# Reworking the tail of the FFN down-projection: finer-grained deferred work, earlier residual loads for the first two row tiles, and a pre-filled output with accumulating stores

A Trainium2 kernel in Tile, reviewed for correctness before it was run.

## The reference

~~~python
import math
import jax, jax.numpy as jnp
from jax import lax
import numpy as np
D_MODEL = 1024
BATCH = 1
SEQ = 256
DEPTH = 1
DEC_BATCH = 1
DEC_SEQ = 256
PAST_LEN = 128
RET_HEADS = 4
RET_QK_DIM = 128
RET_V_DIM = 256
RET_QK_W = RET_HEADS * RET_QK_DIM
RET_V_W = RET_HEADS * RET_V_DIM
RET_CHUNK = 128
MLA_HEADS = 8
MLA_NOPE = 128
MLA_ROPE = 64
MLA_V = 128
Q_LORA = 256
KV_LORA = 128
MLA_QK = MLA_NOPE + MLA_ROPE
MLA_V_W = MLA_HEADS * MLA_V
Q_BLOCK = 128
IN_SPLITS = (RET_QK_W, RET_QK_W, RET_V_W, RET_V_W, Q_LORA, KV_LORA, MLA_ROPE, D_MODEL, D_MODEL)
IN_WIDTH = sum(IN_SPLITS)
D_FF = 2816
CONV_W = 3
ROPE_THETA = 10000.0
LN_EPS = 1e-5
RMS_EPS = 1e-6
DEEPNORM_ALPHA = (2.0 * DEPTH) ** 0.25
DEEPNORM_BETA = (8.0 * DEPTH) ** -0.25
kernel_name = "hybrid_retention_mla_convffn_encoder"
def _layernorm(x):
    xf = x.astype(jnp.float32)
    mu = jnp.mean(xf, axis=-1, keepdims=True)
    xc = xf - mu
    var = jnp.mean(xc * xc, axis=-1, keepdims=True)
    return (xc * lax.rsqrt(var + LN_EPS)).astype(x.dtype)
def _rmsnorm(x, g):
    xf = x.astype(jnp.float32)
    y = xf * lax.rsqrt(jnp.mean(xf * xf, axis=-1, keepdims=True) + RMS_EPS)
    return y.astype(x.dtype) * g
def _rope_tables(seq, dim):
    inv = 1.0 / (ROPE_THETA ** (jnp.arange(0, dim, 2, dtype=jnp.float32) / dim))
    ang = jnp.arange(seq, dtype=jnp.float32)[:, None] * inv[None, :]
    return jnp.cos(ang), jnp.sin(ang)
def _apply_rope(x, cos, sin):
    extra = x.ndim - 3
    c = cos.reshape(cos.shape[0], *([1] * extra), cos.shape[-1])
    s = sin.reshape(sin.shape[0], *([1] * extra), sin.shape[-1])
    xf = x.astype(jnp.float32)
    x1, x2 = jnp.split(xf, 2, axis=-1)
    return jnp.concatenate([x1 * c - x2 * s, x2 * c + x1 * s], axis=-1).astype(x.dtype)
def _retention_one_direction(q, k, v, log_gamma, strict):
    B, S, H, DK = q.shape
    DV = v.shape[-1]
    C = RET_CHUNK
    N = S // C
    qc = q.reshape(B, N, C, H, DK)
    kc = k.reshape(B, N, C, H, DK)
    vc = v.reshape(B, N, C, H, DV)
    idx = jnp.arange(C, dtype=jnp.float32)
    diff = idx[:, None] - idx[None, :]
    keep = (diff > 0) if strict else (diff >= 0)
    decay = jnp.where(keep[None], jnp.exp(log_gamma[:, None, None] * jnp.maximum(diff, 0.0)[None]), 0.0)
    scores = jnp.einsum('bnqhd,bnkhd->bnhqk', qc, kc) * decay[None, None]
    intra = jnp.einsum('bnhqk,bnkhe->bnqhe', scores, vc)
    q_decay = jnp.exp(log_gamma[None, :] * (idx[:, None] + 1.0))
    k_decay = jnp.exp(log_gamma[None, :] * (C - 1.0 - idx)[:, None])
    chunk_decay = jnp.exp(log_gamma * C)
    kv_chunk = jnp.einsum('bnchd,bnche->nbhde', kc * k_decay[None, None, :, :, None], vc)
    def step(state, kv_n):
        return chunk_decay[None, :, None, None] * state + kv_n, state
    _, states = lax.scan(step, jnp.zeros((B, H, DK, DV), jnp.float32), kv_chunk)
    cross = jnp.einsum('bnchd,nbhde->bnche', qc * q_decay[None, None, :, :, None], states)
    return (intra + cross).reshape(B, S, H, DV)
def _bidirectional_retention(q, k, v, decay_fwd, decay_bwd):
    dt = v.dtype
    qf, kf, vf = q.astype(jnp.float32), k.astype(jnp.float32), v.astype(jnp.float32)
    lg_f = jnp.log(jax.nn.sigmoid(decay_fwd.astype(jnp.float32)))
    lg_b = jnp.log(jax.nn.sigmoid(decay_bwd.astype(jnp.float32)))
    o_f = _retention_one_direction(qf, kf, vf, lg_f, False)
    o_b = jnp.flip(_retention_one_direction(jnp.flip(qf, 1), jnp.flip(kf, 1), jnp.flip(vf, 1), lg_b, True), 1)
    return (o_f + o_b).astype(dt)
def _mla_attention(q_nope, q_rope, k_nope, k_rope, v):
    B, S, H, _ = q_nope.shape
    NB = S // Q_BLOCK
    scale = MLA_QK ** -0.5
    def blockify(t):
        return jnp.moveaxis(t.reshape(B, NB, Q_BLOCK, *t.shape[2:]), 1, 0)
    def one_block(args):
        qn, qr = args
        s = jnp.einsum('bqhd,bkhd->bhqk', qn, k_nope) + jnp.einsum('bqhr,bkr->bhqk', qr, k_rope)
        p = jax.nn.softmax(s.astype(jnp.float32) * scale, axis=-1).astype(v.dtype)
        return jnp.einsum('bhqk,bkhe->bqhe', p, v)
    out = lax.map(one_block, (blockify(q_nope), blockify(q_rope)))
    return jnp.moveaxis(out, 0, 1).reshape(B, S, H * MLA_V)
def _dwconv3(a, w, b):
    ap = jnp.pad(a, ((0, 0), (1, 1), (0, 0)))
    return ap[:, :-2] * w[0] + ap[:, 1:-1] * w[1] + ap[:, 2:] * w[2] + b
def _encoder_layer(x, c, w_ada, b_ada, w_in, ret_decay_fwd, ret_decay_bwd, ret_gn_g, w_ret_o,
                   q_norm_g, kv_norm_g, w_uq, w_uk, w_uv, w_mla_o, w_out, ln1_g, ln1_b,
                   w_up, conv_w, conv_b, w_down, ln2_g, ln2_b):
    B, S, D = x.shape
    ada = jax.nn.silu(c) @ w_ada + b_ada
    sh1, sc1, g1, sh2, sc2, g2 = jnp.split(ada[:, None, :], 6, axis=-1)
    cos_r, sin_r = _rope_tables(S, RET_QK_DIM)
    cos_m, sin_m = _rope_tables(S, MLA_ROPE)
    h = _layernorm(x) * (1.0 + sc1) + sh1
    proj = h @ w_in
    offs, acc = [], 0
    for w in IN_SPLITS[:-1]:
        acc += w
        offs.append(acc)
    rq, rk, rv, rg, dq, dkv, kr, gA, gB = jnp.split(proj, offs, axis=-1)
    rq = _apply_rope(rq.reshape(B, S, RET_HEADS, RET_QK_DIM), cos_r, sin_r)
    rk = _apply_rope(rk.reshape(B, S, RET_HEADS, RET_QK_DIM), cos_r, sin_r) * (RET_QK_DIM ** -0.5)
    rv = rv.reshape(B, S, RET_HEADS, RET_V_DIM)
    ro = _bidirectional_retention(rq, rk, rv, ret_decay_fwd, ret_decay_bwd)
    ro = _layernorm(ro).reshape(B, S, RET_V_W) * ret_gn_g
    y_a = (jax.nn.silu(rg) * ro) @ w_ret_o
    cq = _rmsnorm(dq, q_norm_g)
    qm = (cq @ w_uq).reshape(B, S, MLA_HEADS, MLA_QK)
    q_nope, q_rope = qm[..., :MLA_NOPE], _apply_rope(qm[..., MLA_NOPE:], cos_m, sin_m)
    ckv = _rmsnorm(dkv, kv_norm_g)
    k_nope = (ckv @ w_uk).reshape(B, S, MLA_HEADS, MLA_NOPE)
    v_m = (ckv @ w_uv).reshape(B, S, MLA_HEADS, MLA_V)
    k_rope = _apply_rope(kr, cos_m, sin_m)
    y_b = _mla_attention(q_nope, q_rope, k_nope, k_rope, v_m) @ w_mla_o
    merged = jax.nn.sigmoid(gA) * y_a + jax.nn.sigmoid(gB) * y_b
    f = merged @ w_out
    x = _layernorm(DEEPNORM_ALPHA * x + (1.0 + g1) * f) * ln1_g + ln1_b
    h = _layernorm(x) * (1.0 + sc2) + sh2
    a, bgate = jnp.split(h @ w_up, 2, axis=-1)
    a = _dwconv3(a, conv_w, conv_b)
    y = (jax.nn.gelu(a, approximate=False) * bgate) @ w_down
    x = _layernorm(DEEPNORM_ALPHA * x + (1.0 + g2) * y) * ln2_g + ln2_b
    return x
def setup_inputs(seed: int = 0) -> dict:
    key = jax.random.key(seed)
    ks = jax.random.split(key, 32)
    nrm = lambda k, shp, s: jax.random.normal(k, shp, jnp.float32) * s
    L, D = DEPTH, D_MODEL
    base_decay = jnp.log(2.0 ** (5.0 + jnp.arange(RET_HEADS, dtype=jnp.float32)) - 1.0)
    return {
        "x_prompt": nrm(ks[0], (BATCH, SEQ, D), 1.0),
        "x_sample": nrm(ks[1], (DEC_BATCH, DEC_SEQ, D), 1.0),
        "c_prompt": nrm(ks[2], (BATCH, D), 1.0),
        "c_sample": nrm(ks[3], (DEC_BATCH, D), 1.0),
        "w_ada": nrm(ks[4], (L, D, 6 * D), 0.1 * D ** -0.5),
        "b_ada": nrm(ks[5], (L, 6 * D), 0.01),
        "w_in": nrm(ks[6], (L, D, IN_WIDTH), D ** -0.5),
        "ret_decay_fwd": base_decay[None] + nrm(ks[7], (L, RET_HEADS), 0.01),
        "ret_decay_bwd": base_decay[None] + nrm(ks[8], (L, RET_HEADS), 0.01),
        "ret_gn_g": 1.0 + nrm(ks[9], (L, RET_V_W), 0.01),
        "w_ret_o": nrm(ks[10], (L, RET_V_W, D), RET_V_W ** -0.5),
        "q_norm_g": 1.0 + nrm(ks[11], (L, Q_LORA), 0.01),
        "kv_norm_g": 1.0 + nrm(ks[12], (L, KV_LORA), 0.01),
        "w_uq": nrm(ks[13], (L, Q_LORA, MLA_HEADS * MLA_QK), Q_LORA ** -0.5),
        "w_uk": nrm(ks[14], (L, KV_LORA, MLA_HEADS * MLA_NOPE), KV_LORA ** -0.5),
        "w_uv": nrm(ks[15], (L, KV_LORA, MLA_V_W), KV_LORA ** -0.5),
        "w_mla_o": nrm(ks[16], (L, MLA_V_W, D), MLA_V_W ** -0.5),
        "w_out": nrm(ks[17], (L, D, D), DEEPNORM_BETA * D ** -0.5),
        "ln1_g": 1.0 + nrm(ks[18], (L, D), 0.01),
        "ln1_b": nrm(ks[19], (L, D), 0.01),
        "w_up": nrm(ks[20], (L, D, 2 * D_FF), D ** -0.5),
        "conv_w": nrm(ks[21], (L, CONV_W, D_FF), CONV_W ** -0.5),
        "conv_b": nrm(ks[22], (L, D_FF), 0.01),
        "w_down": nrm(ks[23], (L, D_FF, D), DEEPNORM_BETA * D_FF ** -0.5),
        "ln2_g": 1.0 + nrm(ks[24], (L, D), 0.01),
        "ln2_b": nrm(ks[25], (L, D), 0.01),
    }
def reference(x_prompt, x_sample, c_prompt, c_sample, w_ada, b_ada, w_in, ret_decay_fwd, ret_decay_bwd,
              ret_gn_g, w_ret_o, q_norm_g, kv_norm_g, w_uq, w_uk, w_uv, w_mla_o, w_out, ln1_g, ln1_b,
              w_up, conv_w, conv_b, w_down, ln2_g, ln2_b):
    params = (w_ada, b_ada, w_in, ret_decay_fwd, ret_decay_bwd, ret_gn_g, w_ret_o, q_norm_g, kv_norm_g,
              w_uq, w_uk, w_uv, w_mla_o, w_out, ln1_g, ln1_b, w_up, conv_w, conv_b, w_down, ln2_g, ln2_b)
    y_prompt, y_sample = x_prompt, x_sample
    for l in range(DEPTH):
        layer_params = [p[l] for p in params]
        y_prompt = _encoder_layer(y_prompt, c_prompt, *layer_params)
        y_sample = _encoder_layer(y_sample, c_sample, *layer_params)
    return (y_prompt, y_sample)
_first_inputs = setup_inputs
def setup_inputs(seed=0):
    import zlib
    import numpy as np
    out = dict(_first_inputs(seed))
    spreads = {}
    factors = {'b_ada': 5.94,
     'ret_gn_g': 200.0,
     'q_norm_g': 33.517,
     'kv_norm_g': 36.656,
     'ln1_g': 183.349,
     'ln1_b': 180.105,
     'conv_b': 200.0,
     'ln2_g': 186.977,
     'ln2_b': 183.159,
     'w_up': 4.435,
     'conv_w': 5.713,
     'w_down': 4.445}
    for name, (base, spread) in spreads.items():
        noise = np.random.default_rng([zlib.crc32(name.encode()), seed]).standard_normal(out[name].shape)
        drawn = base * np.exp(spread * noise) if base else spread * noise
        out[name] = __import__('jax').numpy.asarray(drawn.astype(out[name].dtype))
    for name, factor in factors.items():
        out[name] = (out[name] * factor).astype(out[name].dtype)
    return out
_narrow_inputs = setup_inputs
def setup_inputs(seed=0):
    out = dict(_narrow_inputs(seed))
    wider = {'ret_gn_g': 5.52, 'ln1_g': 5.34, 'ln1_b': 5.21, 'ln2_g': 6.44, 'ln2_b': 6.44}
    for name, times in wider.items():
        mean = out[name].mean()
        out[name] = (mean + times * (out[name] - mean)).astype(out[name].dtype)
    return out
_drawn_inputs = setup_inputs
def setup_inputs(seed=0):
    import zlib
    import numpy as np
    out = dict(_drawn_inputs(seed))
    spreads = {}
    factors = {}
    for name, (base, spread) in spreads.items():
        noise = np.random.default_rng([zlib.crc32(name.encode()), seed]).standard_normal(out[name].shape)
        drawn = base * np.exp(spread * noise) if base else spread * noise
        out[name] = __import__('jax').numpy.asarray(drawn.astype(out[name].dtype))
    for name, factor in factors.items():
        out[name] = (out[name] * factor).astype(out[name].dtype)
    return out
~~~

## The kernel before

This version passed the check below.

Parts that the change does not touch are left out, as marked.

~~~python
import math
from contextlib import ExitStack
import numpy as np
import concourse.bass as bass
import concourse.tile as tile
from concourse import mybir
from concourse._compat import with_exitstack
F32 = mybir.dt.float32
F32R = mybir.dt.float32r
AF = mybir.ActivationFunctionType
ALU = mybir.AluOpType
AX = mybir.AxisListType
PSUM = bass.MemoryType.PSUM
DRAM = bass.MemoryType.DRAM
PE = mybir.EngineType.PE
FILL_MLA, FILL_RET = 0.46, 7.0
EARLY_GA = 1
NP = 11
WARM_FIRST, WARM_THEN, WARM_FLIP = 9, 16, {1: 5, 3: 2}
IN_ORDER = {PE, mybir.EngineType.Activation, mybir.EngineType.DVE}
D = 1024
S = 256
T = 512
NK = D // 128
HR = 4
HM = 8
DFF = 2816
NF = DFF // 128
OFF_RQ, OFF_RK, OFF_RV, OFF_RG, OFF_DQ, OFF_GA, OFF_GB = 0, 512, 1024, 2048, 3072, 3520, 4544
LATENT = 448
ALPHA = 2.0 ** 0.25
LN_EPS = 1e-5
RMS_EPS = 1e-6
SCALE_M = 192.0 ** -0.5
_CONSTS = {}
# ... lines 36 to 64 left out
_CTAB, _CWHERE = _const_table()
N_CONST = _CTAB.shape[1]
def drain(gen):
    for _ in gen:
        pass
# ... lines 70 to 84 left out
def encoder_kernel(ctx: ExitStack, tc: tile.TileContext, ins, outs):
    nc = tc.nc
    T_BUFS = 72
    cpool = ctx.enter_context(tc.tile_pool(name="cpool", bufs=1))
    tpool = ctx.enter_context(tc.tile_pool(name="tpool", bufs=T_BUFS))
    wpool = ctx.enter_context(tc.tile_pool(name="wpool", bufs=1))
    spool = ctx.enter_context(tc.tile_pool(name="spool", bufs=4))
    pspool = ctx.enter_context(tc.tile_pool(name="pspool", bufs=8, space=PSUM))
    dpool = ctx.enter_context(tc.tile_pool(name="dpool", bufs=1, space=DRAM))
    def t512(dt, name):
        return tpool.tile([128, 512], dt, tag="t", name=name)
    def ps512(name):
        return pspool.tile([128, 512], F32, tag="ps", name=name)
    def small(cols, name):
        return spool.tile([128, cols], F32, tag=f"s{cols}", name=name, bufs=8)
# ... lines 100 to 104 left out
    last_split = []
    def sub(out, a, b, eng=None):
        return (eng or dve).tensor_tensor(out=out, in0=a, in1=b, op=ALU.subtract)
    def mul(out, a, b, eng=None):
        (eng or dve).tensor_tensor(out=out, in0=a, in1=b, op=ALU.mult)
    def add(out, a, b, eng=None):
        (eng or dve).tensor_tensor(out=out, in0=a, in1=b, op=ALU.add)
    def split_into(hi, lo, src, eng=None):
# ... lines 113 to 125 left out
    cst = cpool.tile([128, 128], F32, name="cst")
    tabs = [t512(F32, f"tab{i}") for i in range(4)]
    C = {k: tabs[(a - 128) // 512][:, (a - 128) % 512:(a - 128) % 512 + b - a] if a else cst for k, (a, b) in _CWHERE.items()}
    c16 = cpool.tile([16, 128], F32, name="c16")
# ... lines 130 to 133 left out
    b_rows = cpool.tile([6 * NK, 128], F32, name="b_rows")
# ... lines 135 to 141 left out
    def w_raw(pieces, cols, name):
        raw = wpool.tile([128, 2048], F32, tag="raw", name=name + "_r", bufs=2)
# ... lines 144 to 146 left out
    def w_tiles(name):
        return (wpool.tile([128, 2048], F32R, tag="whi", name=name + "_h", bufs=2),
                wpool.tile([128, 2048], F32R, tag="wlo", name=name + "_l", bufs=2))
# ... lines 150 to 196 left out
    vec_rows = cpool.tile([n_vec, 128], F32, name="vec_rows")
    dbase = cpool.tile([128, 1], F32, name="dbase")
# ... lines 199 to 208 left out
    ones_f = cpool.tile([128, 128], F32, name="ones_f")
    dve.memset(ones_f, 1.0)
    ones = cpool.tile([128, 128], F32R, name="ones")
    dve.tensor_copy(ones, ones_f)
    c16s = cpool.tile([16, 128], F32, name="c16s")
    act.activation(c16s, c16, AF.Silu)
    csil = cpool.tile([128, 2, NK], F32, name="csil")
    c32 = cpool.tile([128, NK, 32], F32, name="c32")
    dve.memset(c32, 0.0)
    bT = cpool.tile([128, 6, NK], F32, name="bT")
# ... lines 219 to 232 left out
    half_m = cpool.tile([128, 4], F32, name="half_m")
# ... lines 234 to 239 left out
    def ln_mv(parts, name):
        st = spool.tile([128, 12], F32, tag="st", name=name + "_st", bufs=6)
# ... lines 242 to 266 left out
    vecs = cpool.tile([128, n_vec], F32, name="vecs")
# ... lines 268 to 275 left out
    sh1 = cpool.tile([128, NK, 2], F32, name="sh1")
    sc1 = cpool.tile([128, NK, 2], F32, name="sc1")
# ... lines 278 to 300 left out
    def modulated(ps_of, sc, sh, k, groups, dst, name, on_act, between=None):
        for g in groups:
            src = ps_of(g)
            cols = slice(g * 256, (g + 1) * 256)
            f = spool.tile([128, 256], F32, tag="mod", name=f"{name}{k}_{g}", bufs=4)
# ... lines 306 to 344 left out
    dscr = dpool.tile([128, 16], F32, name="dscr")
    def decay_start():
        euler = cpool.tile([128, 1], F32, name="euler")
# ... lines 348 to 351 left out
        dtab = cpool.tile([128, 16], F32, name="dtab")
        pool.tensor_tensor(out=dtab, in0=dbase.to_broadcast([128, 16]), in1=C["expo"], op=ALU.pow)
        for i in range(2):
            dst = bass.AP(dscr.tensor, dscr.offset + 256 * i, [[512, HR], [16, 16], [1, 16]])
            nc.gpsimd.dma_start(dst, dtab[64 * i:64 * i + 64, :])
    def decay_tile(h):
        d = t512(F32, f"decay{h}")
        for kt in range(2):
            src = bass.AP(dscr.tensor, dscr.offset + h * 512 + kt * 128, [[1, 128], [1, 256]])
            nc.gpsimd.dma_start(d[:, kt * 256:(kt + 1) * 256], src)
        return d
    sh2 = cpool.tile([128, NK, 2], F32, name="sh2")
    sc2 = cpool.tile([128, NK, 2], F32, name="sc2")
    gates = {}
    def ada_chunk(which, cc):
        col = which * D + cc * 512
        acc = [t512(F32, f"acc{which}_{cc}_{g}") for g in range(2)]
        for kq in range(4):
            for k in range(2):
                raw = t512(F32, f"araw{which}_{cc}_{kq}_{k}")
                nc.sync.dma_start(raw, w_ada[:, kq * 2 + k, col:col + 512])
                for g in range(2):
                    s = csil[:, g, kq * 2 + k:kq * 2 + k + 1]
                    if kq == 0 and k == 0:
                        dve.tensor_scalar(out=acc[g], in0=raw, scalar1=s, scalar2=None, op0=ALU.mult)
                    else:
                        dve.scalar_tensor_tensor(out=acc[g], in0=raw, scalar=s, in1=acc[g],
                                                 op0=ALU.mult, op1=ALU.add)
            yield 0.0
        parts = [split(acc[g], f"accp{which}_{cc}_{g}") for g in range(2)]
        if which in (2, 5):
            bb = t512(F32, f"bb{which}_{cc}")
            nc.gpsimd.dma_start(bb, ins["b_ada"][:, col:col + 512].to_broadcast([128, 512]))
        yield 0.0
        yield 0.0
        for g in range(2):
            ps = ps512(f"ps_sum{which}_{cc}_{g}")
            pe.matmul(ps, ones, parts[g][0], start=True, stop=False)
            pe.matmul(ps, ones, parts[g][1], start=False, stop=True)
            full = t512(F32, f"ada{which}_{cc}_{g}")
            if which in (2, 5):
                dve.scalar_tensor_tensor(out=full, in0=ps, scalar=1.0, in1=bb, op0=ALU.add, op1=ALU.add)
                if which == 5:
                    act.mul(full, full, 1.0 / ALPHA)
                gates[which, g, cc] = full
            else:
                blocks = full.rearrange("p (k f) -> p k f", k=4)
                mul(blocks, ps.rearrange("p (k f) -> p k f", k=4), ident.unsqueeze(1).to_broadcast([128, 4, 128]))
                v = small(4, f"adv{which}_{cc}_{g}")
                dve.reduce_sum(out=v, in_=blocks, axis=AX.X)
                dst, one = (sh2, 0.0) if which == 3 else (sc2, 1.0)
                ks = slice(cc * 4, cc * 4 + 4)
                dve.scalar_tensor_tensor(out=dst[:, ks, g], in0=v, scalar=one, in1=bT[:, which, ks], op0=ALU.add, op1=ALU.add)
        yield 0.86
    with tc.manual_schedule(engines={PE}):
# ... lines 407 to 424 left out
        def gate_b():
            for j in range(1, 4):
                wc = gb_w1[0] if j == 1 else k_cols(w_in, 0, NK, OFF_GB + j * 256, 256, f"wgb{j}")
                for i in range(2):
                    f = 2 * j + i
# ... lines 430 to 437 left out
        def gate_a(js):
            for j in js:
                wc = k_cols(w_in, 0, NK, OFF_GA + j * 256, 256, f"wga{j}")
                for i in range(2):
# ... lines 442 to 448 left out
                    if j < EARLY_GA:
                        act.copy(gA[f], ps)
                    else:
                        act.activation(gA[f], ps, AF.Sigmoid)
        fill_b = chain(gate_b(), gate_a(range(EARLY_GA)))
        def take(gen, cost):
            got = 0.0
            while got < cost:
                try:
                    got += next(gen)
                except StopIteration:
                    return
        with tc.manual_schedule(engines=IN_ORDER - {PE}):
# ... lines 462 to 470 left out
            ada_done(0)
            h_tile(0, lambda: lat_lo(0))
            lat_hi(1)
            h_tile(1, lambda: lat_lo(1))
            flip_x(4)
            flip_x(5)
# ... lines 477 to 486 left out
            for q in range(1, 4):
# ... lines 488 to 499 left out
                if q == 1:
                    gb_part(0, (1,))
                    flip_x(6)
                    flip_x(7)
                else:
                    gb_part(2 * q - 2)
                if q == 2:
# ... lines 507 to 516 left out
        for t in range(4):
            p = ps_lat[t]
            sq = spool.tile([128, 256], F32, tag="mod", name=f"sq{t}", bufs=4)
            ms = small(2, f"ms{t}")
            act.activation(sq, p[:, 0:256], AF.Square, scale=1.0 / 16.0, accum_out=ms[:, 0:1])
            sq = spool.tile([128, 256], F32, tag="mod", name=f"sqk{t}", bufs=4)
            act.activation(sq[:, :128], p[:, 256:384], AF.Square, scale=128.0 ** -0.5, accum_out=ms[:, 1:2])
            rs = rstd_of(ms, RMS_EPS, 2, f"rms{t}")
            lt = t512(F32, f"lat{t}")
            kr = p[:, 384:448]
            ct, st = C["cost"][:, (t % 2) * 64:(t % 2) * 64 + 64], C["sint"][:, (t % 2) * 64:(t % 2) * 64 + 64]
            t1, t2 = small(64, f"kr1_{t}"), small(64, f"kr2_{t}")
            mul(t1, kr, ct)
            mul(t2[:, 0:32], kr[:, 32:64], st[:, 0:32])
            mul(t2[:, 32:64], kr[:, 0:32], st[:, 32:64])
            add(lt[:, 384:448], t1, t2)
            dve.tensor_scalar(out=lt[:, 0:256], in0=p[:, 0:256], scalar1=rs[:, 0:1], scalar2=None, op0=ALU.mult)
            dve.tensor_scalar(out=lt[:, 256:384], in0=p[:, 256:384], scalar1=rs[:, 1:2], scalar2=None, op0=ALU.mult)
            lat.append(lt)
        take(fill_b, 8.0)
# ... lines 537 to 547 left out
        KL = [t512(F32R, f"KL{i}") for i in range(2)]
# ... lines 549 to 554 left out
        act.copy(K2[64:128], ps[0:64])
        sub(KL[0][0:64], ps[0:64], as32(K2[0:64]))
        act.copy(KL[1][64:128], as32(KL[0][0:64]))
        take(fill_b, 2.6)
# ... lines 559 to 563 left out
        def rope(ps, cos, sin, block, name):
            a, b = t512(F32, name + "_a"), t512(F32, name + "_b")
            n = block // 2
            for p0 in range(0, 128, block):
                for i, o in ((p0, p0 + n), (p0 + n, p0)):
                    act.copy(b[o:o + n], ps[i:i + n])
            mul(halves(a), halves(ps), cos.unsqueeze(1).to_broadcast([128, 2, 256]))
            mul(halves(b), halves(b), sin.unsqueeze(1).to_broadcast([128, 2, 256]))
            add(a, a, b)
            return a
        def mla_proj(j):
# ... lines 575 to 586 left out
            for i in range(2):
# ... lines 588 to 595 left out
                if i == 0:
# ... lines 597 to 600 left out
                    act.copy(qa[0:64], qr[0:64])
                    sub(qa[64:128], qr[0:64], as32(qa[0:64]))
                    act.copy(qb[64:128], qr[64:128])
                    sub(qb[0:64], qr[64:128], as32(qb[64:128]))
                    yield 1.3
            v = []
# ... lines 607 to 660 left out
        DF, DW = 2, 4
        def mla():
            units = [(h, g) for h in range(HM) for g in range(2)]
            projs = {j: mla_proj(j) for j in range(4)}
            yield from projs[0]
            for n in range(len(units) + DW):
                if n < len(units):
                    scores(*units[n])
                    yield 1.1
                if n % 4 == 0 and n // 4 + 1 < 4:
                    nxt = projs[n // 4 + 1]
                if n // 4 + 1 < 4:
                    for _ in range(2):
                        c = next(nxt, None)
                        if c is not None:
                            yield c
                if 0 <= n - DF < len(units):
                    flip(*units[n - DF])
                    yield 0.44
                if n // 4 + 1 < 4:
                    c = next(nxt, None) if n % 4 < 3 else None
                    if c is not None:
                        yield c
                    if n % 4 == 3:
                        for c in nxt:
                            yield c
                if 0 <= n - DW:
                    weigh(*units[n - DW])
                    yield 0.65
                if n % 2 and n > 2:
                    next(sums, None)
        later = chain(*[ada_chunk(w, c) for w in (4, 3, 2) for c in range(2)])
        w_down = ins["w_down"][0].rearrange("(k p) f -> p k f", p=128)
        wsum = {(j, i): dpool.tile([128, 528], F32, name=f"wsum{j}_{i}")[:, :512] for j in range(1, 5) for i in range(NP)}
        def presums():
            def block(r, c, i):
                return w_down[:, 2 * i + r, c * 512:(c + 1) * 512]
            def move(dst, src, **kw):
                tc.keep_in_program_order(nc.gpsimd.dma_start(dst, src, **kw))
            def first(i):
                for j, (r, c) in ((1, (0, 1)), (2, (1, 1)), (3, (1, 1)), (4, (1, 0))):
                    move(wsum[j, i], block(r, c, i))
            def second(i):
                move(wsum[1, i], block(0, 0, i), accum_op=ALU.add)
                move(wsum[3, i], block(0, 1, i), accum_op=ALU.add)
            def third(i):
                move(wsum[2, i], wsum[1, i], accum_op=ALU.add)
            def fourth(i):
                move(wsum[4, i], wsum[2, i], accum_op=ALU.add)
            for n in range(NP + 3):
                for d, f in ((3, fourth), (2, third), (1, second), (0, first)):
                    if 0 <= n - d < NP:
                        f(n - d)
                yield
# ... lines 715 to 718 left out
        def out_b():
            for gate in gB + gA[:2 * EARLY_GA]:
                tc.keep_in_program_order(act.activation(gate, gate, AF.Sigmoid))
            for j in range(4):
                wc = k_cols(w_mla_o, 0, NK, j * 256, 256, f"wmo{j}")
                for i in range(2):
                    f = 2 * j + i
                    ps = ps512(f"ps_yb{f}")
                    feat(wc, NK, i * 128, attn, ps)
                    mul(gB[f], gB[f], ps)
                    yB[f] = gB[f]
                    yield 5.2
        ret = {}
        def ret_proj(h):
# ... lines 733 to 738 left out
            qk = []
            for i, (cs, sn) in enumerate((("cosq", "sinq"), ("cosk", "sink"))):
                ps = ps512(f"ps_rqk{h}_{i}")
                feat(wc, NK, i * 128, hT, ps)
# ... lines 743 to 767 left out
        def ret_scores(h, g):
# ... lines 769 to 774 left out
            f = t512(F32, f"sd{h}_{g}")
            mul(halves(f), halves(ps), halves(dec)[:, :, ::-1])
            sd[h, g] = split(f, f"sds{h}_{g}")
        def ret_out(h, g):
# ... lines 779 to 787 left out
            for qt in range(2):
                st = spool.tile([128, 12], F32, tag="st", name=f"lnr{h}_{g}_{qt}_st", bufs=6)
# ... lines 790 to 792 left out
        def ret_norm(h):
            mv = ret_mv.pop(h)
            rs = rstd_of(mv[:, :, :, 1], LN_EPS, 4, f"lnr{h}")
            nb = small(4, f"lnr{h}_nb")
            dve.scalar_tensor_tensor(out=halves(nb), in0=mv[:, :, :, 0], scalar=-1.0, in1=halves(rs), op0=ALU.mult, op1=ALU.mult)
            for g in range(2):
                ps, r = ron[h, g], t512(F32, f"ro{h}_{g}")
                for qt in range(2):
                    n, cols = 2 * g + qt, slice(qt * 256, (qt + 1) * 256)
                    act.activation(r[:, cols], ps[:, cols], AF.Identity, scale=rs[:, n:n + 1], bias=nb[:, n:n + 1])
                ron[h, g] = r
        def ret_flip(h):
# ... lines 805 to 831 left out
        def with_later(gen):
            cost = 0.0
            for c in gen:
                yield c
                cost += c
                if cost > 5.0:
                    cost = 0.0
                    next(later, None)
                    next(sums, None)
        drain(with_later(out_b()))
        drain(with_later(ret_proj(0)))
        for h in range(HR):
            nxt = ret_proj(h + 1) if h + 1 < HR else gate_a(range(EARLY_GA, 4))
            interleave(ret_core(h), with_later(nxt), 6.0 if h + 1 < HR else FILL_RET)
        w_ret_o = ins["w_ret_o"][0].rearrange("(k p) f -> p k f", p=128)
        merged = [None] * NK
        w_out = ins["w_out"][0].rearrange("(k p) f -> p k f", p=128)
        wo = [[None, None] for _ in range(NK)]
        def load_wo(k4, c):
            raw = w_raw(lambda raw: [(kf(raw, 4, 512), w_out[:, k4 * 4:k4 * 4 + 4, c * 512:(c + 1) * 512])], 2048, f"wo{k4}_{c}")
            for k in range(4):
                wo[k4 * 4 + k][c] = split(raw[:, k * 512:(k + 1) * 512], f"wo{k4 * 4 + k}_{c}")
        wro = [k_cols(w_ret_o, 0, NK, 0, 256, "wro0")]
        for j in range(4):
# ... lines 856 to 858 left out
            pss = [ps512(f"ps_ya{2 * j + i}") for i in range(2)]
            for ks in ((range(6), range(6, NK)) if j == 0 else ()):
                for i in range(2):
                    for k in ks:
                        mm3(pss[i], cut(wc, slice(None), k, slice(i * 128, i * 128 + 128)), roT[k], k == 0, k == NK - 1)
            for i in range(2):
                f = 2 * j + i
                ps = pss[i]
                if j:
                    feat(wc, NK, i * 128, roT, ps)
                next(later, None)
                mul(gA[f], gA[f], ps)
                add(gA[f], gA[f], yB[f])
                merged[f] = split(gA[f], f"mg{f}")
            load_wo(j // 2, j % 2)
        wo_done = list(last_split)
        drain(later)
        def row_tile(nm, c, name):
            r = t512(F32, name)
            nc.gpsimd.dma_start(r, ins[nm][:, c * 512:(c + 1) * 512].to_broadcast([128, 512]))
            return r
        ln1g = [row_tile("ln1_g", c, f"ln1g{c}") for c in range(2)]
        ln1b = [row_tile("ln1_b", c, f"ln1b{c}") for c in range(2)]
        x1d = dpool.tile([T, D], F32, name="x1d")
        xn2, scale2 = {}, {}
        def residual(ps, xr, gate, name):
            u = t512(F32, name)
            mul(u, ps, gate)
            dve.scalar_tensor_tensor(out=xr, in0=xr, scalar=ALPHA, in1=u, op0=ALU.mult, op1=ALU.add)
            return u
        def mix_out(t):
            g = t // 2
            xr, us = [], []
            for c in range(2):
                r = t512(F32, f"xr{t}_{c}")
                nc.gpsimd.dma_start(r, x_rows(t)[:, c * 512:(c + 1) * 512])
                xr.append(r)
            pss = [ps512(f"ps_f{t}_{c}") for c in range(2)]
            for c in range(2):
                for k in range(NK):
                    if t == 3 and c == 1 and k == 4:
                        h2_group(0)
                        scale2[2]()
                    mm3(pss[c], cut(merged[k], slice(None), slice(t * 128, t * 128 + 128)), wo[k][c], k == 0, k == NK - 1)
                us.append(residual(pss[c], xr[c], gates[2, g, c], f"u{t}_{c}"))
            mv, rs = ln_mv(xr, f"ln1_{t}")
            for c in range(2):
                dve.scalar_tensor_tensor(out=xr[c], in0=xr[c], scalar=mv[:, 0:1], in1=ln1g[c], op0=ALU.subtract, op1=ALU.mult)
            for c in range(2):
                dve.scalar_tensor_tensor(out=xr[c], in0=xr[c], scalar=rs, in1=ln1b[c], op0=ALU.mult, op1=ALU.add)
                nc.sync.dma_start(x1d[t * 128:(t + 1) * 128, c * 512:(c + 1) * 512], xr[c])
            rs, nb = ln_stats(xr, f"ln2_{t}")
            def scale():
                for c in range(2):
                    r = act.activation(xn2[t][c], xr[c], AF.Identity, scale=rs, bias=nb)
                    if t == 2:
                        tc.keep_in_program_order(r)
            xn2[t], scale2[t] = us if t == 3 else xr, scale
            if t != 2:
                scale()
        h2T = [(t512(F32R, f"h2_{k}_h"), t512(F32R, f"h2_{k}_l")) for k in range(NK)]
        def h2_group(g):
            for kp in range(4):
# ... lines 922 to 927 left out
                for i in range(2):
                    modulated(lambda _: ps[:, i * 256:(i + 1) * 256], sc2, sh2, 2 * kp + i, (g,), h2T[2 * kp + i], "h2m", (0, 1))
        for t in range(4):
            mix_out(t)
# ... lines 932 to 934 left out
        def up_weights(f, small_tiles=False):
# ... lines 936 to 939 left out
            if not small_tiles:
                wc = tuple(kf(w, NK, 256) for w in w_chunk(pieces, 2048, f"wup{f}"))
                return lambda k, i: cut(wc, slice(None), k, slice(i * 128, i * 128 + 128))
            raw = w_raw(pieces, 2048, f"wup{f}")
            parts = [split(raw[:, m * 512:(m + 1) * 512], f"wup{f}_{m}") for m in range(4)]
            return lambda k, i: cut(parts[k // 2], slice(None), slice(k % 2 * 256 + i * 128, k % 2 * 256 + i * 128 + 128))
        def up_mm(wc, pa, pb, cols, between=None):
            for i, p in enumerate((pa, pb)):
                if i and between:
                    between()
                for k in range(NK):
# ... lines 951 to 953 left out
        A = {}
        def half_split(src, name, neg=False):
            w = t512(F32R, name)
            if neg:
                act.mul(w[:, T1], src, -1.0)
                dve.scalar_tensor_tensor(out=w[:, T2], in0=src, scalar=-1.0, in1=as32(w[:, T1]), op0=ALU.mult, op1=ALU.subtract)
            else:
                split_into(w[:, T1], w[:, T2], src)
            return w
        def g_pair(i):
            lo, hi = gT[2 * i], gT[2 * i + 1]
            A[2, i] = half_split(hi[:, T1], f"ga12_{i}")
            sub(lo[:, T2], lo[:, T2], hi[:, T2])
            sub(lo[:, T1], lo[:, T1], lo[:, T2])
            A[5, i] = half_split(lo[:, T2], f"gs1_{i}")
            sub(hi[:, T1], hi[:, T1], lo[:, T1])
            A[6, i] = half_split(lo[:, T1], f"gs2_{i}")
            A[3, i] = half_split(hi[:, T1], f"gs4_{i}")
            sub(hi[:, T1], hi[:, T2], lo[:, T1])
        def late_split(p, i):
            if (p, i) not in A:
                hi = gT[2 * i + 1]
                A[p, i] = half_split({7: hi[:, T1], 4: hi[:, T2]}[p], f"gp{p}_{i}", p == 4)
        def up_act(f, pa, pb):
# ... lines 978 to 980 left out
            dve.scalar_tensor_tensor(out=av_[:, :, 1:256], in0=pv[:, :, 0:255], scalar=convw[:, 0, f:f + 1],
                                     in1=av_[:, :, 1:256], op0=ALU.mult, op1=ALU.add)
            dve.scalar_tensor_tensor(out=av_[:, :, 0:255], in0=pv[:, :, 1:256], scalar=convw[:, 2, f:f + 1],
                                     in1=av_[:, :, 0:255], op0=ALU.mult, op1=ALU.add)
            act.activation(a, a, AF.Gelu)
            mul(a, a, pb)
            gT[f] = a
        def up_done(f):
            if f % 2 == 0:
                A[1, f // 2] = half_split(gT[f][:, T1], f"ga11_{f // 2}")
            else:
                g_pair(f // 2)
        def wd(r, c, i):
            return w_down[:, 2 * i + r, c * 512:(c + 1) * 512]
        def pp_weights(i0, n):
            return w_chunk(lambda raw: [(raw[:, (2 * m + r) * 512:(2 * m + r + 1) * 512], wd(r, 0, i0 + m))
                                        for m in range(n) for r in range(2)], 1024 * n, f"wp{i0}")
        def prod(bank, p, i, s, wc, c0, start, stop, skip=False):
            a = A[p, i]
            mm3(bank, (a[:, s * 128:s * 128 + 128], a[:, 256 + s * 128:384 + s * 128]), cut(wc, slice(None), slice(c0, c0 + 512)),
                start, stop, skip)
        def pp_mm(i0, n, wc):
            for m in range(n):
                for r in range(2):
                    for s in range(2):
                        prod(b12[r][s], 1 + r, i0 + m, s, wc, (2 * m + r) * 512, i0 + m == 0, i0 + m == NP - 1)
        EARLY = 3
        early = []
        for f in range(EARLY):
            with tc.issue_after(wo_done[0]), tc.issue_after(wo_done[1]):
                wc = up_weights(f, f == EARLY - 1)
            pa, pb = ps512(f"ps_a{f}"), ps512(f"ps_b{f}")
            up_mm(wc, pa, pb, slice(0, 256), (lambda: h2_group(1)) if f == EARLY - 1 else None)
            early.append((wc, pa, pb))
        for f in range(EARLY):
            wc, pa, pb = early[f]
            up_mm(wc, pa, pb, slice(256, 512))
            up_act(f, pa, pb)
            up_done(f)
        b12 = None
        for f in range(EARLY, NF - 1):
            wc = up_weights(f)
            pa, pb = ps512(f"ps_a{f}"), ps512(f"ps_b{f}")
            up_mm(wc, pa, pb, slice(0, 512))
            up_act(f, pa, pb)
            up_done(f)
            if f >= 4:
                next(later2, None)
            if f % 4 == 1 and f >= 5:
                if b12 is None:
                    b12 = [[ps512(f"ps_d{r}_{s}") for s in range(2)] for r in (1, 2)]
                pp_mm((f - 5) // 2, 2, pp_weights((f - 5) // 2, 2))
        drain(later2)
        x2 = [[None, None] for _ in range(4)]
        st2 = [spool.tile([128, 12], F32, tag="st2", name=f"st2_{t}", bufs=4) for t in range(4)]
        ln2g, ln2b = [], []
        def x1_rows(t, c):
            return x1d[t * 128:(t + 1) * 128, c * 512:(c + 1) * 512]
        def load_x2(t, c):
            x2[t][c] = t512(F32, f"x2_{t}_{c}")
            nc.sync.dma_start(x2[t][c], x1_rows(t, c))
        def load_ln2():
            for c in range(2):
                ln2g.append(row_tile("ln2_g", c, f"ln2g{c}"))
                ln2b.append(row_tile("ln2_b", c, f"ln2b{c}"))
        def gated(t, c, part, name, sign=1.0):
            u = t512(F32, f"{name}{t}_{c}")
            if sign > 0:
                mul(u, part, gates[5, t // 2, c])
            else:
                dve.scalar_tensor_tensor(out=u, in0=part, scalar=sign, in1=gates[5, t // 2, c], op0=ALU.mult, op1=ALU.mult)
            return u
        def to_x(t, c, part, name, sign=1.0):
            nc.gpsimd.dma_start(x1_rows(t, c), gated(t, c, part, name, sign), accum_op=ALU.add)
        def finish(t, c, ps, more):
            add(more, more, ps)
            to_x(t, c, more, "v")
        def stats2(t, c):
            dve.bn_stats(out=st2[t][:, 6 * c:6 * c + 6], in_=x2[t][c])
        def norm_out(t, queues):
            mv = small(2, f"mv2_{t}")
            dve.bn_aggr(out=mv, in_=st2[t])
            rs = rstd_of(mv[:, 1:2], LN_EPS / ALPHA ** 2, 1, f"ln3_{t}")
            dst = outs[t // 2][0, (t % 2) * 128:(t % 2) * 128 + 128, :]
            for cc in range(2):
                y = x2[t][cc]
                dve.scalar_tensor_tensor(out=y, in0=y, scalar=mv[:, 0:1], in1=ln2g[cc], op0=ALU.subtract, op1=ALU.mult)
            for cc in range(2):
                y = x2[t][cc]
                dve.scalar_tensor_tensor(out=y, in0=y, scalar=rs, in1=ln2b[cc], op0=ALU.mult, op1=ALU.add)
                queues[cc].dma_start(dst[:, cc * 512:(cc + 1) * 512], y)
        CH = [(0, 4), (4, 4), (8, 3)]
        def job_weights(p, i0, n):
            def src(i):
                return wd(1, 1, i) if p == 3 else wsum[{5: 1, 6: 2, 7: 3, 4: 4}[p], i]
            return w_chunk(lambda raw: [(raw[:, m * 512:(m + 1) * 512], src(i0 + m)) for m in range(n)], 512 * n, f"w{p}_{i0}")
        jobs = [("pp", 8, 2), (5, 0, 4), (5, 4, 4), ("pp", 10, 1), (5, 8, 3)]
        jobs += [(p, i0, n) for p in (6, 3, 7, 4) for i0, n in CH]
        at = {(p, i0): j for j, (p, i0, n) in enumerate(jobs)}
        banks, v, v0, w, n7 = {}, [None] * 2, [None] * 2, [None] * 2, [None] * 2
        def bank_of(p):
            key = {3: 5, 4: 7}.get(p, p)
            if key not in banks:
                banks[key] = [ps512(f"ps_d{key}_{s}") for s in range(2)]
            return banks[key]
        def keep(dst, src, name):
            for s in range(2):
                dst[s] = t512(F32, f"{name}{s}")
                act.copy(dst[s], src[s])
        def v_sum(s):
            sub(v[s], banks[6][s], v[s])
            add(w[s], v[s], w[s])
        def rest(t, c, part, sign):
            (sub if sign < 0 else add)(x2[t][c], x2[t][c], gated(t, c, part, "vr"))
            stats2(t, c)
        def norm_first(t):
            for c in range(2):
                stats2(t, c)
            norm_out(t, (nc.gpsimd, nc.gpsimd))
        todo = []
        todo += [(at["pp", 10], 1.4, lambda s=s: finish(s, 0, b12[1][s], v0[s])) for s in range(2)]
        todo += [(at[6, 8], 1.4, lambda s=s: v_sum(s)) for s in range(2)]
        todo += [(at[5, 8], 0.37, lambda i=i: late_split(7, i)) for i in range(NP)]
        todo += [(at[6, 8], 0.75, lambda s=s: to_x(2 + s, 0, v[s], "va", -1.0)) for s in range(2)]
        todo += [(at[6, 8], 0.69, lambda s=s: to_x(2 + s, 1, w[s], "va")) for s in range(2)]
        todo += [(at[3, 8], 1.4, lambda s=s: finish(s, 1, banks[5][s], v[s])) for s in range(2)]
        todo += [(at[5, 8], 0.37, lambda i=i: late_split(4, i)) for i in range(NP)]
        todo += [(at[7, 0], 0.1, lambda: [load_x2(2 + s, 1) for s in range(2)])]
        todo += [(at[7, 8], 2.1, lambda s=s: rest(2 + s, 1, n7[s], 1)) for s in range(2)]
        todo += [(at[7, 4], 0.1, lambda: [load_x2(s, c) for s in range(2) for c in range(2)])]
        todo += [(at[7, 8], 0.1, lambda: [load_x2(2 + s, 0) for s in range(2)])]
        todo += [(at[7, 8], 4.9, lambda s=s: norm_first(s)) for s in range(2)]
        def job_mm(j, ss=range(2)):
            p, i0, n = jobs[j]
            if p == "pp":
                return pp_mm(i0, n, wj[j])
            for s in ss:
                for m in range(n):
                    i = i0 + m
                    prod(bank_of(p)[s], p, i, s, wj[j], m * 512, i == 0 and p not in (3, 4), i == NP - 1, p in (5, 3, 7, 4))
        def job_weights_of(j):
            p, i0, n = jobs[j]
            wj[j] = pp_weights(i0, n) if p == "pp" else job_weights(p, i0, n)
        wj = {}
        with tc.manual_schedule(engines=IN_ORDER):
            f = NF - 1
            wc = up_weights(f)
            pa, pb = ps512(f"ps_a{f}"), ps512(f"ps_b{f}")
            up_mm(wc, pa, pb, slice(0, 512))
            job_weights_of(0)
            up_act(f, pa, pb)
            for j, (p, i0, n) in enumerate(jobs):
                cost = 0.0
                if j - 1 == at["pp", 10]:
                    keep(v, b12[0], "dv")
                    keep(v0, b12[0], "dv0_")
                if j - 1 == at[5, 8]:
                    keep(w, banks[5], "dw")
                if j - 1 == at[7, 8]:
                    keep(n7, banks[7], "dn")
                if j + 1 < len(jobs):
                    job_weights_of(j + 1)
                    cost += 2.3 if jobs[j + 1][2] == 4 or jobs[j + 1][1:] == (8, 2) else 1.75
                if j == 6:
                    load_ln2()
                if p in (7, 4):
                    for i in range(i0, i0 + n):
                        late_split(p, i)
                if (p, i0) not in ((4, 4), (4, 8)):
                    job_mm(j)
                elif i0 == 8:
                    for s in range(2):
                        job_mm(j - 1, (s,))
                        job_mm(j, (s,))
                if j == 0:
                    up_done(f)
                    continue
                room = n * (4 if p == "pp" else 2) * 0.68
                for item in list(todo):
                    after, c, what = item
                    if after < j and (cost + c <= room or (p, i0) == (4, 8)):
                        what()
                        cost += c
                        todo.remove(item)
            for s in range(2):
                rest(2 + s, 0, banks[7][s], -1)
                norm_out(2 + s, (nc.sync, nc.scalar if s else nc.sync))
_INS = ["x_prompt", "x_sample", "c_prompt", "c_sample", "w_ada", "b_ada", "w_in", "ret_decay_fwd", "ret_decay_bwd",
        "ret_gn_g", "w_ret_o", "q_norm_g", "kv_norm_g", "w_uq", "w_uk", "w_uv", "w_mla_o", "w_out", "ln1_g", "ln1_b",
        "w_up", "conv_w", "conv_b", "w_down", "ln2_g", "ln2_b"]
_OUTS = [((1, 256, 1024), "float32"), ((1, 256, 1024), "float32")]
def kernel(**inputs):
    import concourse.bacc as _bacc
    from concourse.bass_utils import run_bass_kernel_spmd as _run
    nc = _bacc.Bacc("TRN2", target_bir_lowering=False, num_devices=1)
    arrays, args = {}, {}
    for name in _INS + ["cst"]:
        a = _CTAB if name == "cst" else np.ascontiguousarray(inputs[name])
        arrays[f"in_{name}_dram"] = a
        args[name] = nc.dram_tensor(f"in_{name}_dram", a.shape, mybir.dt.from_np(a.dtype), kind="ExternalInput").ap()
    outs = [nc.dram_tensor(f"out_{i}_dram", shape, mybir.dt.from_np(np.dtype(dtype)), kind="ExternalOutput").ap()
            for i, (shape, dtype) in enumerate(_OUTS)]
    with tile.TileContext(nc, schedule_with_timeline_sim=True) as tc:
        encoder_kernel(tc, args, outs)
    r = _run(nc, [arrays], core_ids=[0])
    return tuple(r.results[0][f"out_{i}_dram"] for i in range(len(_OUTS)))
~~~

## The change

The deferred Vector and Scalar work that fills the gaps between the last down-projection jobs becomes generators, so that it can be issued one instruction at a time against each job's budget. Row tiles 0 and 1 now take their second-half update straight into the `x2` tiles in SBUF instead of going through an accumulate into `x1d`. Their output rows are pre-filled with `ln2_b`, and the normalised product is added by an accumulating DMA, which removes one Vector pass. The loads of `x2` move to fixed jobs so that the data is there when needed and the kernel's tail gets shorter.

~~~diff
--- before.py
+++ after.py
@@ -1042,8 +1042,10 @@
         def load_ln2():
             for c in range(2):
                 ln2g.append(row_tile("ln2_g", c, f"ln2g{c}"))
                 ln2b.append(row_tile("ln2_b", c, f"ln2b{c}"))
+                for t in range(2):
+                    nc.gpsimd.dma_start(out_rows(t, c), ln2b[c])
         def gated(t, c, part, name, sign=1.0):
             u = t512(F32, f"{name}{t}_{c}")
             if sign > 0:
                 mul(u, part, gates[5, t // 2, c])
@@ -1051,25 +1053,43 @@
                 dve.scalar_tensor_tensor(out=u, in0=part, scalar=sign, in1=gates[5, t // 2, c], op0=ALU.mult, op1=ALU.mult)
             return u
         def to_x(t, c, part, name, sign=1.0):
             nc.gpsimd.dma_start(x1_rows(t, c), gated(t, c, part, name, sign), accum_op=ALU.add)
+        def finish_far(t, c, ps, more):
+            add(more, more, ps)
+            yield 0.69
+            to_x(t, c, more, "v")
+            yield 0.69
         def finish(t, c, ps, more):
             add(more, more, ps)
-            to_x(t, c, more, "v")
+            yield 0.69
+            u = gated(t, c, more, "v")
+            yield 0.69
+            add(x2[t][c], x2[t][c], u)
+            yield 0.69
+            stats2(t, c)
+            yield 0.69
         def stats2(t, c):
             dve.bn_stats(out=st2[t][:, 6 * c:6 * c + 6], in_=x2[t][c])
-        def norm_out(t, queues):
+        def norm_out(t, queues=None):
             mv = small(2, f"mv2_{t}")
             dve.bn_aggr(out=mv, in_=st2[t])
             rs = rstd_of(mv[:, 1:2], LN_EPS / ALPHA ** 2, 1, f"ln3_{t}")
-            dst = outs[t // 2][0, (t % 2) * 128:(t % 2) * 128 + 128, :]
+            yield 0.4
             for cc in range(2):
                 y = x2[t][cc]
                 dve.scalar_tensor_tensor(out=y, in0=y, scalar=mv[:, 0:1], in1=ln2g[cc], op0=ALU.subtract, op1=ALU.mult)
-            for cc in range(2):
+                if queues is None:
+                    act.mul(y, y, rs)
+                    nc.gpsimd.dma_start(out_rows(t, cc), y, accum_op=ALU.add)
+                yield 0.75
+            for cc in range(2) if queues else ():
                 y = x2[t][cc]
                 dve.scalar_tensor_tensor(out=y, in0=y, scalar=rs, in1=ln2b[cc], op0=ALU.mult, op1=ALU.add)
-                queues[cc].dma_start(dst[:, cc * 512:(cc + 1) * 512], y)
+                queues[cc].dma_start(out_rows(t, cc), y)
+                yield 0.75
+        def out_rows(t, c):
+            return outs[t // 2][0, (t % 2) * 128:(t % 2) * 128 + 128, c * 512:(c + 1) * 512]
         CH = [(0, 4), (4, 4), (8, 3)]
         def job_weights(p, i0, n):
             def src(i):
                 return wd(1, 1, i) if p == 3 else wsum[{5: 1, 6: 2, 7: 3, 4: 4}[p], i]
@@ -1088,29 +1108,33 @@
                 dst[s] = t512(F32, f"{name}{s}")
                 act.copy(dst[s], src[s])
         def v_sum(s):
             sub(v[s], banks[6][s], v[s])
+            yield 0.69
             add(w[s], v[s], w[s])
+            yield 0.69
         def rest(t, c, part, sign):
-            (sub if sign < 0 else add)(x2[t][c], x2[t][c], gated(t, c, part, "vr"))
+            u = gated(t, c, part, "vr")
+            yield 0.69
+            (sub if sign < 0 else add)(x2[t][c], x2[t][c], u)
+            yield 0.69
             stats2(t, c)
-        def norm_first(t):
-            for c in range(2):
-                stats2(t, c)
-            norm_out(t, (nc.gpsimd, nc.gpsimd))
+            yield 0.69
+        def one(cost, f, *a):
+            f(*a)
+            yield cost
+        def lazy(make):
+            yield from make()
         todo = []
-        todo += [(at["pp", 10], 1.4, lambda s=s: finish(s, 0, b12[1][s], v0[s])) for s in range(2)]
-        todo += [(at[6, 8], 1.4, lambda s=s: v_sum(s)) for s in range(2)]
-        todo += [(at[5, 8], 0.37, lambda i=i: late_split(7, i)) for i in range(NP)]
-        todo += [(at[6, 8], 0.75, lambda s=s: to_x(2 + s, 0, v[s], "va", -1.0)) for s in range(2)]
-        todo += [(at[6, 8], 0.69, lambda s=s: to_x(2 + s, 1, w[s], "va")) for s in range(2)]
-        todo += [(at[3, 8], 1.4, lambda s=s: finish(s, 1, banks[5][s], v[s])) for s in range(2)]
-        todo += [(at[5, 8], 0.37, lambda i=i: late_split(4, i)) for i in range(NP)]
-        todo += [(at[7, 0], 0.1, lambda: [load_x2(2 + s, 1) for s in range(2)])]
-        todo += [(at[7, 8], 2.1, lambda s=s: rest(2 + s, 1, n7[s], 1)) for s in range(2)]
-        todo += [(at[7, 4], 0.1, lambda: [load_x2(s, c) for s in range(2) for c in range(2)])]
-        todo += [(at[7, 8], 0.1, lambda: [load_x2(2 + s, 0) for s in range(2)])]
-        todo += [(at[7, 8], 4.9, lambda s=s: norm_first(s)) for s in range(2)]
+        todo += [(at["pp", 10], lazy(lambda s=s: finish_far(s, 0, b12[1][s], v0[s]))) for s in range(2)]
+        todo += [(at[5, 8], one(0.37, late_split, 7, i)) for i in range(4)]
+        todo += [(at[6, 8], v_sum(s)) for s in range(2)]
+        todo += [(at[6, 8], lazy(lambda s=s: one(0.75, to_x, 2 + s, 0, v[s], "va", -1.0))) for s in range(2)]
+        todo += [(at[6, 8], lazy(lambda s=s: one(0.69, to_x, 2 + s, 1, w[s], "va"))) for s in range(2)]
+        todo += [(at[3, 8], lazy(lambda s=s: finish(s, 1, banks[5][s], v[s]))) for s in range(2)]
+        todo += [(at[5, 8], one(0.37, late_split, p, i)) for p in (7, 4) for i in range(NP) if p == 4 or i > 3]
+        todo += [(at[3, 8], norm_out(s)) for s in range(2)]
+        todo += [(at[7, 8], lazy(lambda s=s: rest(2 + s, 1, n7[s], 1))) for s in range(2)]
         def job_mm(j, ss=range(2)):
             p, i0, n = jobs[j]
             if p == "pp":
                 return pp_mm(i0, n, wj[j])
@@ -1142,8 +1166,20 @@
                     job_weights_of(j + 1)
                     cost += 2.3 if jobs[j + 1][2] == 4 or jobs[j + 1][1:] == (8, 2) else 1.75
                 if j == 6:
                     load_ln2()
+                if j == at[3, 0]:
+                    for s in range(2):
+                        load_x2(s, 1)
+                if j == at[3, 8]:
+                    for s in range(2):
+                        load_x2(s, 0)
+                if j == at[7, 4]:
+                    for s in range(2):
+                        load_x2(2 + s, 1)
+                if j == at[7, 8]:
+                    for s in range(2):
+                        load_x2(2 + s, 0)
                 if p in (7, 4):
                     for i in range(i0, i0 + n):
                         late_split(p, i)
                 if (p, i0) not in ((4, 4), (4, 8)):
@@ -1155,17 +1191,22 @@
                 if j == 0:
                     up_done(f)
                     continue
                 room = n * (4 if p == "pp" else 2) * 0.68
-                for item in list(todo):
-                    after, c, what = item
-                    if after < j and (cost + c <= room or (p, i0) == (4, 8)):
-                        what()
+                while todo and cost < room:
+                    k = next((k for k, (after, _) in enumerate(todo) if after < j), None)
+                    if k is None:
+                        break
+                    c = next(todo[k][1], None)
+                    if c is None:
+                        del todo[k]
+                    else:
                         cost += c
-                        todo.remove(item)
+            for _, what in todo:
+                drain(what)
             for s in range(2):
-                rest(2 + s, 0, banks[7][s], -1)
-                norm_out(2 + s, (nc.sync, nc.scalar if s else nc.sync))
+                drain(rest(2 + s, 0, banks[7][s], -1))
+                drain(norm_out(2 + s, (nc.sync, nc.scalar if s else nc.sync)))
 _INS = ["x_prompt", "x_sample", "c_prompt", "c_sample", "w_ada", "b_ada", "w_in", "ret_decay_fwd", "ret_decay_bwd",
         "ret_gn_g", "w_ret_o", "q_norm_g", "kv_norm_g", "w_uq", "w_uk", "w_uv", "w_mla_o", "w_out", "ln1_g", "ln1_b",
         "w_up", "conv_w", "conv_b", "w_down", "ln2_g", "ln2_b"]
 _OUTS = [((1, 256, 1024), "float32"), ((1, 256, 1024), "float32")]
~~~

## The check

The check is the build for the chip, then a run in the instruction-level simulator with its race detector on. The run must end, and the outputs must be finite and agree with the reference within bounds. The ways it can end:

A. it passes
B. a data race: two accesses to the same memory (SBUF, PSUM or DRAM) that nothing orders, a PSUM bank conflict among them
C. a semaphore race: a wait that different increments can meet, or an increment or clear that is not ordered with a wait and can change what the wait sees
D. deadlock or hang: instructions wait on each other for ever, whether the build finds the cycle, the simulator stops, or the run times out
E. NaN or inf turns up in an output or on the way
F. wrong values: finite, but they differ from the reference by more than the check allows
G. a read of memory that was never written or still holds another tile's data, or an access out of bounds
H. the build refuses the kernel: no space, an operand or instruction that the hardware rules do not allow, or a check of the builder such as low-precision accumulation
I. the chip stops the program with an error

## The review, before the run

Job indices: ("pp",10)=3, (5,8)=4, (6,8)=7, (3,0)=8, (3,8)=10, (7,4)=12, (7,8)=13, (4,8)=16.

**Statistics tiles (least trust).** `norm_out(t)` runs `dve.bn_aggr(out=mv, in_=st2[t])` over all 12 columns. `stats2(t, c)` fills only columns `6*c:6*c+6`, so each tile needs both halves.
- Before the change, `norm_first` called `stats2(t, c)` for both values of c on tiles 0 and 1. The change deletes it.
- The remaining callers are `finish` and `rest`. `finish` is queued only as `finish(s, 1, banks[5][s], v[s])`, which writes columns 6:12 for t = 0, 1.
- `rest` is called for `2 + s` with c = 1 and c = 0, so tiles 2 and 3 are complete.
- Column half 0 of tiles 0 and 1 goes through `finish_far`, which ends in `to_x`, and then through `load_x2(s, 0)` at job 10. Neither calls `stats2`, and `norm_out` does not either.

So `st2[0][:, 0:6]` and `st2[1][:, 0:6]` are never written. Tag `st2` has four tiles, `bufs=4` and no earlier user, so no older data lies there. The simulator's fill for unwritten memory is NaN. `bn_aggr` merges the NaN half with the real half, so `mv` is NaN. `rs` follows, then `y`, then rows 0–255, which are all of the prompt output. The slot itself exists, because `stats2(s, 1)` is the first write, so slot allocation gives the build no reason to object.

**Order of the queue against the fixed loads.** Tracing the budgets:
- Jobs 4–5 finish both `finish_far`, so `to_x(s, 0)` precedes `load_x2(s, 0)` at job 10.
- Job 8 runs both `v_sum` and `to_x(2, 0)`. Job 9 runs `to_x(3, 0)`, `to_x(2, 1)` and `to_x(3, 1)`. The loads of tiles 2 and 3 come at jobs 12 and 13. Safe.
- `finish` runs in jobs 11–12, after `load_x2(s, 1)` at job 8. `norm_out(0)` and `norm_out(1)` run in jobs 12–13, after `load_x2(s, 0)`. Safe.
- `rest(2+s, 1)` runs in jobs 14–15, after `keep(n7, banks[7])` at job 14. Safe.

**Generators.** `lazy` delays reading `v[s]`, `w[s]`, `n7[s]` and `banks[5]` until the first step. Generator bodies do not run at construction. `s=s` binds correctly. Leftovers are drained.

**PSUM.** `banks[5]` is copied by `keep(w, ...)` before p = 3 adds to it. `finish` reads it after job 10. `b12` is read in job 4, and `banks[7]` first needs slots at job 11. The order of slots is unchanged.

**SBUF slots (72).** Around job 8, A[6], A[3], A[7] and A[4] account for 44. Gates, ln2 rows, v/w, x2 and temporaries add about 18. Loading `x2` early fits.

**Output pre-fill.** `nc.gpsimd.dma_start(out_rows(t, c), ln2b[c])` must land before the accumulating `dma_start(out_rows(t, cc), y, accum_op=ALU.add)`. The Trainium skill's DMA page ("DMA: Bandwidth & Descriptors") says that sharing a queue does not order two DMAs. This rests on dependency tracking of the external output, which the shown code does not settle. In time the accumulate follows `bn_aggr`, so the statistics would trip first under per-instruction checks.

**Numerics and operands.** `rs*((x-mean)*g) + b` is algebraically unchanged. `act.mul(y, y, rs)` passes a per-partition operand, where the other `act.mul` calls shown pass a constant. This is a small build risk.

The missing half of the statistics is both a read of unwritten bytes and a source of NaN. Since the simulator fills such bytes rather than refusing the read, NaN is the likelier symptom.

Chances: A 3, B 5, C 1, D 2, E 53, F 2, G 30, H 3, I 1.

Forecast: E.

## The result

The version read memory that it had not written, or went out of bounds.

~~~text
RuntimeError: Attempt to read data for sbuf tensor st2_0_7233 (id: 1066) accessed memory that's partially uninitialized
~~~

## The repair

A later version passed the same check. Against the failing version:

~~~diff
--- before.py
+++ after.py
@@ -1126,19 +1126,19 @@
             yield from make()
         todo = []
         todo += [(at["pp", 10], lazy(lambda s=s: finish_far(s, 0, b12[1][s], v0[s]))) for s in range(2)]
         todo += [(at[5, 8], one(0.37, late_split, 7, i)) for i in range(4)]
         todo += [(at[6, 8], v_sum(s)) for s in range(2)]
         todo += [(at[6, 8], lazy(lambda s=s: one(0.75, to_x, 2 + s, 0, v[s], "va", -1.0))) for s in range(2)]
         todo += [(at[6, 8], lazy(lambda s=s: one(0.69, to_x, 2 + s, 1, w[s], "va"))) for s in range(2)]
         todo += [(at[3, 8], lazy(lambda s=s: finish(s, 1, banks[5][s], v[s]))) for s in range(2)]
         todo += [(at[5, 8], one(0.37, late_split, p, i)) for p in (7, 4) for i in range(NP) if p == 4 or i > 3]
-        todo += [(at[3, 8], norm_out(s)) for s in range(2)]
+        todo += [(at[3, 8], chain(one(0.69, stats2, s, 0), norm_out(s))) for s in range(2)]
         todo += [(at[7, 8], lazy(lambda s=s: rest(2 + s, 1, n7[s], 1))) for s in range(2)]
         def job_mm(j, ss=range(2)):
             p, i0, n = jobs[j]
             if p == "pp":
                 return pp_mm(i0, n, wj[j])
             for s in ss:
                 for m in range(n):
                     i = i0 + m
                     prod(bank_of(p)[s], p, i, s, wj[j], m * 512, i == 0 and p not in (3, 4), i == NP - 1, p in (5, 3, 7, 4))
~~~

## Why

**The fault.** `norm_out(t)` runs `dve.bn_aggr(out=mv, in_=st2[t])`, which reads all 12 columns of the statistics tile. The only writer of these tiles is `stats2(t, c)`, which fills `st2[t][:, 6 * c:6 * c + 6]`. Each tile therefore needs one call with c = 0 and one with c = 1 before it is aggregated. Everything from the allocation of `st2` to the end of the kernel is printed, and it holds no other reader or writer of these tiles.

Before the change, `norm_first(t)` made both calls in its loop `for c in range(2): stats2(t, c)` and then called `norm_out`. The change deleted `norm_first` and queued `norm_out(s)` directly.

Tiles 0 and 1 then receive statistics only from the new `finish`, which ends in `stats2(t, c)` and is queued only as `finish(s, 1, banks[5][s], v[s])`. That writes columns 6 to 11. Column half 0 goes through `finish_far` and `to_x` into `x1d`, and comes back with `load_x2(s, 0)`. No step on that path calls `stats2`. Tiles 2 and 3 are complete, because `rest` runs for both halves of each.

**How the message arises.** The loop over `todo` always advances the first eligible entry. Both `finish(s, 1, ...)` entries and both `norm_out(s)` entries become eligible after `at[3, 8]`, and the `finish` entries stand earlier in the list. So columns 6:12 of `st2[0]` are written first, and then `bn_aggr` reads 0:12 with 0:6 never written. This matches "partially uninitialized" and the tile name `st2_0`. Tile 1 has the same gap, and its entry comes later.

**The repair.** The changed entry is `chain(one(0.69, stats2, s, 0), norm_out(s))`. It places the missing call directly in front of `norm_out(s)`, so columns 0:6 are written before `bn_aggr` reads them.

The data it summarises is ready. The entry is eligible only for j > `at[3, 8]`, and `load_x2(s, 0)` is issued at j == `at[3, 8]`. `to_x(s, 0, ...)` is queued in the entries eligible after `at["pp", 10]`, several jobs earlier. `one` is a generator, so `x2[s][0]` is looked up only when it is stepped.

This is a cure and not a silencing. The first half is computed from real data, as in the version before the change, and no constant fill hides the read. The repaired version also passed the comparison with the reference.

**Lines not involved.** The repair leaves these as they were:
- the pre-fill of the output with `ln2b[c]` and the accumulating DMA onto it;
- `act.mul(y, y, rs)`;
- the moved `load_x2` calls;
- the generator form of `v_sum` and `rest`, and the `to_x` calls stepped through `one` or `finish_far`.

All of them are in the version that passed.

**Not settled.** The message names the tile but not the instruction. That it was `bn_aggr` follows from its being the only reader. The body of `chain` is left out above, and that it runs its generators one after the other is taken from its other uses.

## On a chip

Yes, by the code: `bn_aggr` would merge whatever bytes lay in the first six columns into the mean and variance, so the final layer norm (the one with `ln2_g` and `ln2_b`) would be wrong on row tiles 0 and 1, which are all rows of the prompt output. Nothing shown says what those bytes hold on a chip, and no chip run is shown.

## The review in hindsight

The review named the cause exactly but chose E, with G second at 30. The deciding step was to list the callers: "`stats2(t, c)` fills only columns `6*c:6*c+6`, so each tile needs both halves", followed by the finding that `finish` serves only c = 1 for tiles 0 and 1.

The wrong step came at the end: "Since the simulator fills such bytes rather than refusing the read, NaN is the likelier symptom." It assumed that the fill with NaN was the first thing to object. The run reported the read itself, before any NaN was reported. The kernel code could not have settled which report comes first. The finding itself, a read of columns no instruction writes, was already the wording of G, and NaN would only have been its consequence.

Its open doubts about the order of the pre-fill and about `act.mul(y, y, rs)` did not come true. Both lines are unchanged in the version that passed.

## What to carry to other kernels

When a helper that bundles several steps is deleted and its work spread over new paths, list each write it made and find the new line that makes it, for every index. A tile filled in slices and read whole needs one writer per slice on every path; here one half went through DRAM and lost its statistics call. In this check, a read of bytes never written can be reported at the read itself, as uninitialised memory, before any NaN reaches an output.
